# A change to a kernel

A Trainium2 kernel in Tile. Each change is traced through the code before it is run; then its result is given, and at the end why.

## The inputs

From the reference program:

~~~python
D_MODEL = 1024
BATCH = 1
SEQ = 256
DEPTH = 2
MIX_WIDTH = D_MODEL
GM_HEADS = 4
GM_WIDTH = MIX_WIDTH // 2
GM_HEAD_DIM = GM_WIDTH // GM_HEADS
GM_CHUNK = 128
GLA_HEADS = 4
GLA_WIDTH = MIX_WIDTH - GM_WIDTH
GLA_DV = GLA_WIDTH // GLA_HEADS
GLA_KEY_WIDTH = GLA_WIDTH // 2
GLA_DK = GLA_KEY_WIDTH // GLA_HEADS
GLA_GATE_RANK = 16
GLA_TAU = 16.0
GLA_CHUNK = 64
IN_COLS = 2 * GM_WIDTH + 2 * GLA_KEY_WIDTH + 2 * GLA_WIDTH + GLA_GATE_RANK
D_FF = 2816
N_EXPERTS = 8
TOP_K = 2
D_FF_EXPERT = 3584
N_DENSE = (DEPTH + 1) // 2
N_MOE = DEPTH // 2
LN_EPS = 1e-5
RMS_EPS = 1e-6
DEEPNORM_ALPHA = (2 * DEPTH) ** 0.25
DEEPNORM_BETA = (8 * DEPTH) ** -0.25
kernel_name = 'hybrid_gmlp_gla_deepnorm_moe'
_drawn_inputs = setup_inputs
def setup_inputs(seed: int = 0) -> dict:
    key = jax.random.key(seed)
    ks = jax.random.split(key, 22)
    nrm = jax.random.normal
    f32 = jnp.float32
    D = D_MODEL
    return {
        'x': nrm(ks[0], (BATCH, SEQ, D), f32),
        'w_in': nrm(ks[1], (DEPTH, D, IN_COLS), f32) * D ** -0.5,
        'gm_ws': nrm(ks[2], (DEPTH, GM_HEADS, GM_CHUNK, GM_CHUNK), f32) * GM_CHUNK ** -0.5,
        'gm_bs': 1.0 + 0.1 * nrm(ks[3], (DEPTH, GM_HEADS, GM_CHUNK), f32),
        'gm_ln_g': 1.0 + 0.1 * nrm(ks[4], (DEPTH, GM_WIDTH), f32),
        'gm_ln_b': 0.02 * nrm(ks[5], (DEPTH, GM_WIDTH), f32),
        'gla_wa2': nrm(ks[6], (DEPTH, GLA_GATE_RANK, GLA_KEY_WIDTH), f32) * GLA_GATE_RANK ** -0.5,
        'gla_ba': 0.1 * nrm(ks[7], (DEPTH, GLA_KEY_WIDTH), f32),
        'gla_norm_g': 1.0 + 0.1 * nrm(ks[8], (DEPTH, GLA_WIDTH), f32),
        'w_out': nrm(ks[9], (DEPTH, MIX_WIDTH, D), f32) * MIX_WIDTH ** -0.5 * DEEPNORM_BETA,
        'ln_mix_g': 1.0 + 0.1 * nrm(ks[10], (DEPTH, D), f32),
        'ln_mix_b': 0.02 * nrm(ks[11], (DEPTH, D), f32),
        'ffn_w_gate': nrm(ks[12], (N_DENSE, D, D_FF), f32) * D ** -0.5,
        'ffn_w_up': nrm(ks[13], (N_DENSE, D, D_FF), f32) * D ** -0.5,
        'ffn_w_down': nrm(ks[14], (N_DENSE, D_FF, D), f32) * D_FF ** -0.5 * DEEPNORM_BETA,
        'router_w': nrm(ks[15], (N_MOE, D, N_EXPERTS), f32) * D ** -0.5,
        'exp_w_gate': nrm(ks[16], (N_MOE, N_EXPERTS, D, D_FF_EXPERT), f32) * D ** -0.5,
        'exp_w_up': nrm(ks[17], (N_MOE, N_EXPERTS, D, D_FF_EXPERT), f32) * D ** -0.5,
        'exp_w_down': nrm(ks[18], (N_MOE, N_EXPERTS, D_FF_EXPERT, D), f32) * D_FF_EXPERT ** -0.5 * DEEPNORM_BETA,
        'ln_ffn_g': 1.0 + 0.1 * nrm(ks[19], (DEPTH, D), f32),
        'ln_ffn_b': 0.02 * nrm(ks[20], (DEPTH, D), f32),
    }
def setup_inputs(seed=0):
    import zlib
    import numpy as np
    out = dict(_drawn_inputs(seed))
    spreads = {}
    factors = {'gm_ln_b': 8.0, 'gla_ba': 5.099}
    for name, (base, spread) in spreads.items():
        noise = np.random.default_rng([zlib.crc32(name.encode()), seed]).standard_normal(out[name].shape)
        drawn = base * np.exp(spread * noise) if base else spread * noise
        out[name] = __import__('jax').numpy.asarray(drawn.astype(out[name].dtype))
    for name, factor in factors.items():
        out[name] = (out[name] * factor).astype(out[name].dtype)
    return out
~~~

## The kernel

This version passes the check below. Parts that the changes do not touch are left out, as marked.

~~~python
from contextlib import ExitStack
import concourse.bass as bass
import concourse.tile as tile
from concourse import mybir
from concourse.masks import make_identity
from concourse._compat import with_exitstack
F32 = mybir.dt.float32
F32R = mybir.dt.float32r
I32 = mybir.dt.int32
AF = mybir.ActivationFunctionType
ALU = mybir.AluOpType
AX = mybir.AxisListType
P = 128
D = 1024
KT = D // P
DEPTH = 2
H = 4
FF = 2816
FE = 3584
NE = 8
ALPHA = float((2 * DEPTH) ** 0.25)
LN_EPS = 1e-5
RMS_EPS = 1e-6
TAU = 16.0
NS = 15
NR = 6
NC = 3
NQ = 5
LEAD = 18
LEAD_E = 8
@with_exitstack
def trunk(ctx: ExitStack, tc: tile.TileContext, x, w_in, gm_ws, gm_bs, gm_ln_g, gm_ln_b, gla_wa2, gla_ba,
          gla_norm_g, w_out, ln_mix_g, ln_mix_b, ffn_g, ffn_u, ffn_d, router_w, exp_g, exp_u, exp_d,
          ln_ffn_g, ln_ffn_b, out):
    nc = tc.nc
    x = x[0]
    out = out[0]
    const = ctx.enter_context(tc.tile_pool(name="const", bufs=1))
    wt = ctx.enter_context(tc.tile_pool(name="wt", bufs=1))
    act = ctx.enter_context(tc.tile_pool(name="act", bufs=2))
    ps_y = ctx.enter_context(tc.tile_pool(name="psy", bufs=4, space=bass.MemoryType.PSUM))
    ps_w = ctx.enter_context(tc.tile_pool(name="psw", bufs=4, space=bass.MemoryType.PSUM))
    def f4(name, dt=F32, shape=(P, D)):
        return act.tile(list(shape), dt, tag="f4", name=name, bufs=2)
    def s2(name, dt=F32, shape=(P, 512)):
        return act.tile(list(shape), dt, tag="s2", name=name, bufs=13)
    def s1(name, dt=F32, shape=(P, 256)):
        return act.tile(list(shape), dt, tag="s1", name=name, bufs=8)
    def tiny(name, n, dt=F32):
        return act.tile([P, n], dt, tag="tiny", name=name, bufs=16, padded_shape=[P, 32])
    def psy(name, shape=(P, 512), dt=F32):
        return ps_y.tile(list(shape), dt, tag="y", name=name)
    def psw(name, shape=(P, 512), dt=F32):
        return ps_w.tile(list(shape), dt, tag="w", name=name)
    ctx.enter_context(tc.manual_schedule())
    xf = [f4(f"xin{tb}") for tb in range(2)]
    nc.sync.dma_start(xf[0], x[0:P, :])
    warm = const.tile([P, 1], F32, name="warm")
    nc.vector.memset(warm, 0.0)
    nc.scalar.activation(warm, warm, AF.Gelu)
    ident = const.tile([P, P], F32, name="ident")
    make_identity(nc, ident)
    tri = const.tile([P, P], F32, name="tri")
    nc.gpsimd.memset(tri, 1.0 / TAU)
    nc.gpsimd.affine_select(tri, tri, pattern=[[1, P]], compare_op=ALU.is_ge, fill=0.0, base=0,
                            channel_multiplier=-1)
    nc.gpsimd.memset(tri[0:64, 64:128], 0.0)
    suf = const.tile([P, P], F32, name="suf")
    nc.gpsimd.memset(suf, 1.0 / TAU)
    nc.gpsimd.affine_select(suf, suf, pattern=[[-1, P]], compare_op=ALU.is_ge, fill=0.0, base=-1,
                            channel_multiplier=1)
    nc.gpsimd.memset(suf[64:128, 0:64], 0.0)
    cmask = const.tile([P, 2], F32, name="cmask")
    nc.gpsimd.memset(cmask, 0.0)
    nc.gpsimd.memset(cmask[0:64, 0:1], 1.0)
    nc.gpsimd.memset(cmask[64:128, 1:2], 1.0)
    tri_r = const.tile([P, P], F32R, name="tri_r")
    nc.vector.tensor_copy(tri_r, tri)
    suf_r = const.tile([P, P], F32R, name="suf_r")
    nc.vector.tensor_copy(suf_r, suf)
    cind_r = const.tile([P, 2], F32R, name="cind_r")
    nc.vector.tensor_scalar(cind_r, cmask, 1.0 / TAU, None, op0=ALU.mult)
    mask_i = tri.bitcast(I32)
    mhalf = const.tile([P, 4], F32, name="mhalf")
    nc.gpsimd.memset(mhalf, -0.5)
    qbd = []
    scT = []
    for tb in range(2):
        t = const.tile([P, 2, 2, P], F32, name=f"qbd{tb}")
        nc.gpsimd.memset(t, 0.0)
        qbd.append(t)
        t = const.tile([P, H, P], F32, name=f"scT{tb}")
        nc.gpsimd.memset(t, 0.0)
        scT.append(t)
    idle = list(range(NS))
    class Stream:
        def __init__(self):
            self.plan, self.index, self.parts, self.raw, self.held = [], {}, {}, {}, {}
            self.loaded = self.split = self.freed = 0
            self.hold = False
            self.now = self.at = 0
            self.lead, self.reserve = LEAD, NR
        def add(self, key, src, a, b, pieces=1, ticks=4):
            self.index[key] = len(self.plan)
            self.plan.append((src, a, b, pieces, self.at))
            self.at += ticks
        def cols(self, key, w, c0, n, pieces=(1, 1), ticks=None):
            v = w[:, c0:c0 + n].rearrange("(k p) n -> p k n", p=P)
            kk = 2048 // n
            for u in range(KT // kk):
                self.add((*key, u), v[:, u * kk:u * kk + kk, :], kk, n, pieces[u], ticks or kk)
        def rows(self, key, w, r0, ticks=4):
            self.add(key, w[r0:r0 + 256, :].rearrange("(k p) n -> p k n", p=P), 2, D, 1, ticks)
        def slot(self, name, dt, a, b):
            n = idle.pop(0)
            t = wt.tile([P, 2048], dt, tag=f"w{n}", name=name)
            return t[:, 0:a * b].rearrange("p (a b) -> p a b", a=a), n
        def load(self):
            i = self.loaded
            src, a, b, pieces, _ = self.plan[i]
            self.raw[i] = r, _ = self.slot(f"r{i}", F32, a, b)
            n = a // pieces
            for q in range(0, a, n):
                nc.sync.dma_start(r[:, q:q + n, :], src[:, q:q + n, :])
            self.loaded += 1
        def convert(self):
            for _ in self.converting():
                pass
        def converting(self):
            i = self.split
            src, a, b, pieces, _ = self.plan[i]
            if i == self.loaded:
                self.load()
            r, slot = self.raw.pop(i)
            h, sh = self.slot(f"h{i}", F32R, a, b)
            l, sl = self.slot(f"l{i}", F32R, a, b)
            n = a // pieces
            for q in range(0, a, n):
                split(h[:, q:q + n, :], l[:, q:q + n, :], r[:, q:q + n, :])
                yield
            idle.append(slot)
            self.parts[i] = h, l
            self.held[i] = sh, sl
            self.split += 1
        def pump(self, most=100, lead=None):
            lead = lead or self.lead
            while True:
                while self.loaded < len(self.plan) and (
                        len(idle) > 1 + max(0, self.freed + self.reserve - self.split)):
                    self.load()
                if not most or self.split == len(self.plan) or len(idle) < 2:
                    break
                if self.plan[self.split][4] > self.now + lead:
                    break
                self.convert()
                most -= 1
        def get(self, key):
            i = self.index[key]
            while self.split <= i:
                self.convert()
            return self.parts[i]
        def free(self, key):
            assert self.index[key] == self.freed, (key, self.index[key], self.freed)
            self.parts.pop(self.freed)
            idle.extend(self.held.pop(self.freed))
            self.freed += 1
    W = Stream()
    class Task:
        def __init__(self, gen):
            self.gen, self.wait, self.over = gen, 0, False
            side.append(self)
            self.step()
        def step(self):
            try:
                self.wait = next(self.gen)
            except StopIteration:
                self.over = True
        def finish(self):
            while not self.over:
                self.step()
    side = []
    def tick(n=1):
        for _ in range(n):
            for t in list(side):
                if not t.over:
                    t.wait -= 1
                    if t.wait <= 0:
                        t.step()
            side[:] = [t for t in side if not t.over]
            W.now += 1
            W.pump(0 if W.hold else 100)
    def mm3(ps, xh, xl, wh, wl, start, stop):
        nc.tensor.matmul(ps, xh, wh, start=start, stop=False)
        nc.tensor.matmul(ps, xh, wl, start=False, stop=False)
        nc.tensor.matmul(ps, xl, wh, start=False, stop=stop)
    def split(dst_h, dst_l, src):
        nc.scalar.activation(dst_h, src, AF.Copy)
        nc.vector.tensor_tensor(dst_l, src, dst_h.bitcast(F32), op=ALU.subtract)
    def bcast(v, n):
        return v.rearrange("(o n) -> o n", o=1).broadcast_to([P, n])
    def load_gb(g, b, nm):
        r = []
        for v, n in ((g, "g"), (b, "b")):
            r.append([])
            for hf in range(2):
                t = s2(f"{n}{nm}{hf}")
                nc.gpsimd.dma_start(t, bcast(v[hf * 512:hf * 512 + 512], 512))
                r[-1].append(t)
        return r
    def rsqrt(dst, src, eps, n):
        nc.vector.tensor_scalar(dst, src, eps, None, op0=ALU.add)
        nc.gpsimd.tensor_tensor(dst, dst, mhalf[:, 0:n], op=ALU.pow)
    def norm(y, st, gt, bt, nm):
        mv = tiny(f"mv{nm}", 2)
        nc.vector.bn_aggr(mv, st)
        rs = tiny(f"rs{nm}", 1)
        rsqrt(rs, mv[:, 1:2], LN_EPS, 1)
        for hf in range(2):
            s = slice(hf * 512, hf * 512 + 512)
            nc.vector.scalar_tensor_tensor(y[:, s], y[:, s], mv[:, 0:1], gt[hf], op0=ALU.subtract, op1=ALU.mult)
            nc.vector.scalar_tensor_tensor(y[:, s], y[:, s], rs, bt[hf], op0=ALU.mult, op1=ALU.add)
    def to_T(tb, nm, xT):
        xh = act.tile([P, KT, P], F32R, tag="xh", name=f"xh{nm}{tb}")
        xl = act.tile([P, KT, P], F32R, tag="xl", name=f"xl{nm}{tb}")
        xT[tb] = xh, xl
        for hf in range(2):
            tp = psw(f"tp{nm}{tb}{hf}", (P, 4, P))
            for j in range(4):
                c = (hf * 4 + j) * P
                nc.tensor.transpose(tp[:, j, :], xf[tb][:, c:c + P], ident)
            split(xh[:, hf * 4:hf * 4 + 4, :], xl[:, hf * 4:hf * 4 + 4, :], tp)
            if hf == 0:
                yield 2
    def ln_T(py, tb, gb, nm, xT, lag, release):
        W.hold = True
        st = tiny(f"st{nm}{tb}", 12)
        for hf in range(2):
            s = slice(hf * 512, hf * 512 + 512)
# ... lines 239 to 248 left out
    def boundary(mm, py, gb, nm, xT, release=True):
        W.lead = 100
        mm(0)
        W.lead = LEAD
        t0 = Task(ln_T(py, 0, gb, nm, xT, 8, False))
        mm(1)
        t0.finish()
        return Task(ln_T(py, 1, gb, nm, xT, 10, release))
    def products(keys, xT, n, nm, done, ready=None, paired=False):
        if paired:
            for i, key in enumerate(keys):
                ps = [psw(f"{nm}{i}{tb}") for tb in range(2)]
                for u in range(2):
                    wh, wl = W.get((*key, u))
                    for tb in range(2):
                        xh, xl = xT[tb]
                        for j in range(4):
                            k = 4 * u + j
                            mm3(ps[tb], xh[:, k, :], xl[:, k, :], wh[:, j, :], wl[:, j, :], k == 0, k == KT - 1)
                            tick()
                        if u == 1:
                            done(i, tb, ps[tb])
                    W.free((*key, u))
            return
        for tb in range(2):
            if tb == 1 and ready is not None:
                ready.finish()
            for i, key in enumerate(keys):
                p = psw(f"{nm}{i}{tb}")
                kk = 2048 // n
                for u in range(KT // kk):
                    wh, wl = W.get((*key, u))
                    xh, xl = xT[tb]
                    for j in range(kk):
                        k = u * kk + j
                        mm3(p[:, 0:n], xh[:, k, :], xl[:, k, :], wh[:, j, :], wl[:, j, :], k == 0, k == KT - 1)
                        tick()
                    if tb == 1:
                        W.free((*key, u))
                done(i, tb, p)
    def transposed_parts(sg, nm, kt):
        tp = psw(f"th{nm}", (P, 4, P))
        for j in range(kt):
            nc.tensor.transpose(tp[:, j, :], sg[:, j * P:(j + 1) * P], ident)
        ch = act.tile([P, 4, P], F32R, tag="ch", name=f"ch{nm}", bufs=4)
        cl = act.tile([P, 4, P], F32R, tag="cl", name=f"cl{nm}", bufs=4)
        split(ch[:, 0:kt, :], cl[:, 0:kt, :], tp[:, 0:kt, :])
        return ch, cl
    def row_mm(py, key, ck, cl, first, last):
        wh, wl = W.get(key)
        for j in range(2):
            for hf in range(2):
                s = slice(hf * 512, hf * 512 + 512)
                mm3(py[hf], ck[:, j, :], cl[:, j, :], wh[:, j, s], wl[:, j, s], first and j == 0, last and j == 1)
            tick(2)
    wa_h, wa_l, wa2 = [], [], []
    stage = const.tile([P, P], F32, name="stage")
    nc.gpsimd.memset(stage, 0.0)
    cols = const.tile([P, H * DEPTH], F32, name="cols")
    def column_vectors():
        stp = psy("stp", (P, P))
        nc.tensor.transpose(stp, stage, ident)
        nc.vector.tensor_copy(cols, stp[:, 0:H * DEPTH])
    def bs_col(l, h):
        return cols[:, H * l + h:H * l + h + 1]
    def small_weights(l, queue, lag):
        t = s1(f"wa{l}", F32, (P, KT, 16))
        queue.dma_start(t, w_in[l, :, 2560:2576].rearrange("(k p) n -> p k n", p=P))
        t2 = const.tile([17, 256], F32, name=f"wa2_{l}")
        queue.dma_start(t2[0:16, :], gla_wa2[l])
        queue.dma_start(t2[16:17, :], gla_ba[l:l + 1, :])
        th = const.tile([P, KT, 16], F32R, name=f"wah{l}")
        tl = const.tile([P, KT, 16], F32R, name=f"wal{l}")
        yield lag
        split(th, tl, t)
        wa_h.append(th)
        wa_l.append(tl)
        wa2.append(t2)
    rw_h = const.tile([P, KT, NE], F32R, name="rw_h")
    rw_l = const.tile([P, KT, NE], F32R, name="rw_l")
    def router_weights():
        t = s1("rw", F32, (P, KT, NE))
        nc.gpsimd.dma_start(t, router_w[0].rearrange("(k p) n -> p k n", p=P))
        yield 40
        split(rw_h, rw_l, t)
    def mixer_plan(l):
        if l == 0:
            W.cols(("qk", l), w_in[l], 1024, 512, (4, 2), 8)
            W.cols(("v", l), w_in[l], 1536, 512, ticks=8)
        else:
            W.cols(("qk", l), w_in[l], 1024, 512)
            W.cols(("v", l), w_in[l], 1536, 512)
            W.at += 16
        W.cols(("gv", l), w_in[l], 512, 512)
        W.cols(("gu", l), w_in[l], 0, 512)
        W.at += 16
        W.cols(("og", l), w_in[l], 2048, 512)
        W.at += 8
        W.rows(("wo", l, 0), w_out[l], 0, 8)
        for u in range(1, 4):
            W.rows(("wo", l, u), w_out[l], u * 256)
        W.at += 12
    def mixer_small(l, queue):
        gmg = s2(f"gmg{l}")
        gmb = s2(f"gmb{l}")
        wsn = s2(f"wsn{l}", F32, (P, H, P))
        ngb = s2(f"ngb{l}")
        queue.dma_start(gmg, bcast(gm_ln_g[l], 512))
        queue.dma_start(gmb, bcast(gm_ln_b[l], 512))
        queue.dma_start(wsn, gm_ws[l].rearrange("h t s -> t h s"))
        queue.dma_start(ngb, bcast(gla_norm_g[l], 512))
        nc.gpsimd.affine_select(wsn, wsn, pattern=[[0, H], [-1, P]], compare_op=ALU.is_ge, fill=0.0, base=0,
                                channel_multiplier=1)
        return gmg, gmb, wsn, ngb
    def mixer(l, xT, small, ready, nxT):
        gmg, gmb, wsn, ngb = small
        wsT = s2(f"wsT{l}", F32, (P, H, P))
        pms = [None, None]
        cat = [[None, None], [None, None]]
        tasks = {}
        def gated(i, tb, p):
            if i == 0:
                tasks["gv", tb] = Task(gated_v(tb, p))
            else:
                tasks["gu", tb] = Task(gated_u(tb, p))
        def gated_v(tb, p):
            gv = s2(f"gv{l}{tb}")
            nc.scalar.activation(gv, p, AF.Gelu)
            st = tiny(f"gst{l}{tb}", 24)
            mv = tiny(f"gmv{l}{tb}", 8)
            rs = tiny(f"grs{l}{tb}", 4)
            for h in range(H):
                nc.vector.bn_stats(st[:, h * 6:h * 6 + 6], gv[:, h * P:(h + 1) * P])
# ... lines 382 to 407 left out
        def gated_u(tb, p):
            gu = s2(f"gu{l}{tb}")
            nc.scalar.activation(gu, p, AF.Gelu)
            yield 5
            tasks["gv", tb].finish()
            for h in range(H):
                s = slice(h * P, (h + 1) * P)
                nc.vector.scalar_tensor_tensor(gu[:, s], pms[tb][:, h, :], bs_col(l, h), gu[:, s],
                                               op0=ALU.add, op1=ALU.mult)
            yield 4
            cat[tb][0] = transposed_parts(gu, f"a{l}{tb}", 4)
# ... lines 419 to 421 left out
        def attend(i, tb, p):
            if i == 0:
                pqk[tb] = p
            else:
                vs[tb] = s2(f"v{l}{tb}")
                nc.scalar.activation(vs[tb], p, AF.Copy)
        def attention():
            yield 5 if l else 14
            z = psy(f"z{l}", (P, 2, 256))
            for tb in range(2):
# ... lines 432 to 436 left out
                pa = psy(f"pa{l}{tb}", (16, P))
                for k in range(KT):
                    mm3(pa, wa_h[l][:, k, :], wa_l[l][:, k, :], xh[:, k, :], xl[:, k, :], k == 0, k == KT - 1)
                aT = s1(f"aT{l}{tb}", F32, (17, P))
                nc.gpsimd.memset(aT, 1.0)
                nc.vector.tensor_copy(aT[0:16, :], pa)
                yield 5
                nc.tensor.matmul(z[:, tb, :], aT, wa2[l], start=True, stop=True)
            e = s2(f"e{l}", F32, (P, 2, 256))
            la = s2(f"la{l}", F32, (P, 2, 256))
            lh = s2(f"lh{l}", F32R, (P, 2, 256))
            ll = s2(f"ll{l}", F32R, (P, 2, 256))
            nc.scalar.activation(e, z, AF.Abs)
            nc.scalar.activation(e, e, AF.Exp, scale=-1.0)
# ... lines 451 to 456 left out
            for tb in range(2):
                pb = psy(f"pb{l}{tb}")
                for i, m in enumerate((tri_r, suf_r)):
                    o = pb[:, i * 256:i * 256 + 256]
                    nc.tensor.matmul(o, m, lh[:, tb, :], start=True, stop=False)
                    nc.tensor.matmul(o, m, ll[:, tb, :], start=False, stop=True)
                for p in range(2):
                    o = pd[:, tb, p * 2:p * 2 + 2]
                    nc.tensor.matmul(o, lh[:, tb, p * P:p * P + P], cind_r, start=True, stop=False)
                    nc.tensor.matmul(o, ll[:, tb, p * P:p * P + P], cind_r, start=False, stop=True)
                ebs = s2(f"ebs{l}{tb}")
                nc.scalar.activation(ebs, pb, AF.Exp)
                einv = s1(f"einv{l}{tb}")
                nc.scalar.activation(einv, pb[:, 0:256], AF.Exp, scale=-1.0)
                ebss.append(ebs)
                einvs.append(einv)
            dec = tiny(f"dec{l}", 8)
            nc.scalar.activation(dec, pd.rearrange("p a b -> p (a b)"), AF.Exp)
            yield 3
            qks, kdms, kTs = [], [], []
            for tb in range(2):
                ebs = ebss[tb]
                qk = s2(f"qkd{l}{tb}")
                nc.vector.scalar_tensor_tensor(qk[:, 0:256], pqk[tb][:, 0:256], 0.125, ebs[:, 0:256],
                                               op0=ALU.mult, op1=ALU.mult)
                nc.vector.tensor_tensor(qk[:, 256:512], pqk[tb][:, 256:512], einvs[tb], op=ALU.mult)
                kdm = s2(f"kdm{l}{tb}", F32, (P, 2, 256))
                for c in range(2):
                    if tb == 1 and c == 1:
# ... lines 486 to 490 left out
            for tb in range(2):
                yield 4
                pt = psy(f"qkT{l}{tb}")
                for j in range(4):
                    nc.tensor.transpose(pt[:, j * P:(j + 1) * P], qks[tb][:, j * P:(j + 1) * P], ident)
                kT = s1(f"kT{l}{tb}", F32, (P, 2, P))
                nc.scalar.activation(kT.rearrange("p a b -> p (a b)"), pt[:, 256:512], AF.Copy)
                for hh in range(2):
                    r = slice(64 * hh, 64 * hh + 64)
                    nc.scalar.activation(qbd[tb][r, :, hh, :], pt[r, 0:256].rearrange("p (a b) -> p a b", a=2),
                                         AF.Copy)
                kTs.append(kT)
            S = [None] * 4
            for c in range(3):
                tb = c // 2
                pk = psy(f"kv{l}{c}", (P, 2, 256))
                for p in range(2):
                    nc.tensor.matmul(pk[:, p, :], kdms[tb][:, c % 2, p * P:p * P + P],
                                     vs[tb][:, p * 256:p * 256 + 256], start=True, stop=True)
                s = s1(f"S{l}{c}", F32, (P, 2, P))
                for hh in range(2):
                    r = slice(64 * hh, 64 * hh + 64)
# ... lines 513 to 517 left out
                            nc.vector.scalar_tensor_tensor(s[r, p, :], S[c][r, p, :], dec[r, d:d + 1],
                                                           pk[r, p, hh * P:hh * P + P], op0=ALU.mult, op1=ALU.add)
                S[c + 1] = s
                yield 2
            for tb in range(2):
                psc = psy(f"sc{l}{tb}", (P, H, P))
                for p in range(2):
                    nc.tensor.matmul(psc[:, 2 * p:2 * p + 2, :], kTs[tb][:, p, :], qbd[tb][:, p, :, :],
                                     start=True, stop=True)
                nc.vector.copy_predicated(scT[tb], mask_i.unsqueeze(1).to_broadcast([P, H, P]), psc)
            for tb in range(2):
                yield 3
                po = psy(f"o{l}{tb}", (P, H, P))
                for h in range(H):
                    p, hh = divmod(h, 2)
                    for c in (2 * tb, 2 * tb + 1):
                        r = slice(64 * (c % 2), 64 * (c % 2) + 64)
                        nc.tensor.matmul(po[r, h, :], scT[tb][:, h, r], vs[tb][:, h * P:(h + 1) * P], start=True,
                                         stop=c == 0)
                        if c > 0:
                            nc.tensor.matmul(po[r, h, :], qbd[tb][:, p, hh, r], S[c][:, p, :], start=False, stop=True)
                sq = s2(f"sq{l}{tb}", F32, (P, H, P))
                nc.scalar.activation(sq, po, AF.Square)
                ms = tiny(f"ms{l}{tb}", 4)
                nc.vector.tensor_reduce(ms, sq, axis=AX.X, op=ALU.add)
                nc.vector.tensor_scalar(ms, ms, 1.0 / P, RMS_EPS, op0=ALU.mult, op1=ALU.add)
                nc.gpsimd.tensor_tensor(ms, ms, mhalf, op=ALU.pow)
                on = s2(f"on{l}{tb}", F32, (P, H, P))
                for h in range(H):
                    nc.vector.scalar_tensor_tensor(on[:, h, :], po[:, h, :], ms[:, h:h + 1],
                                                   ngb[:, h * P:(h + 1) * P], op0=ALU.mult, op1=ALU.mult)
                ons[tb] = on
        def out_gate(i, tb, p):
            tasks["og", tb] = Task(gate_o(tb, p))
        def gate_o(tb, p):
            sg = s2(f"sg{l}{tb}")
            nc.scalar.activation(sg, p, AF.Silu)
            tasks["att"].finish()
            nc.vector.tensor_tensor(sg, ons[tb].rearrange("p a b -> p (a b)"), sg, op=ALU.mult)
            yield 3
            cat[tb][1] = transposed_parts(sg, f"b{l}{tb}", 4)
        tasks["att"] = Task(attention())
        products([("qk", l), ("v", l)], xT, 512, f"qv{l}", attend, ready, l == 0)
        products([("gv", l), ("gu", l)], xT, 512, f"gm{l}", gated)
        products([("og", l)], xT, 512, f"og{l}", out_gate)
        gb = load_gb(ln_mix_g[l], ln_mix_b[l], f"mix{l}")
        py = [[psy(f"wo{l}{tb}{hf}") for hf in range(2)] for tb in range(2)]
        def out_mm(u, tb):
            tasks["gu", tb].finish()
            if u >= 2:
                tasks["og", tb].finish()
            ch, cl = cat[tb][u // 2]
            s = slice(2 * (u % 2), 2 * (u % 2) + 2)
            row_mm(py[tb], ("wo", l, u), ch[:, s, :], cl[:, s, :], u == 0, u == 3)
            if tb == 1:
                W.free(("wo", l, u))
        out_mm(0, 0)
        out_mm(0, 1)
        return boundary(lambda tb: [out_mm(u, tb) for u in (1, 2, 3)], py, gb, f"m{l}", nxT,
                        l + 1 < DEPTH)
    def hidden(pg, pu, nm, n):
        sg = s2(f"sg{nm}")
        nc.scalar.activation(sg[:, 0:n], pg[:, 0:n], AF.Silu)
        nc.vector.tensor_tensor(sg[:, 0:n], pu[:, 0:n], sg[:, 0:n], op=ALU.mult)
        return sg
    GROUPS = [(c, min(512, FF - c)) for c in range(0, FF, 512)]
    def ffn_plan():
        for g, (c0, n) in enumerate(GROUPS):
            W.cols(("fg", g), ffn_g[0], c0, n)
            W.cols(("fu", g), ffn_u[0], c0, n)
            W.at += 16
            if 0 < g < len(GROUPS) - 1:
                for u in range(2):
                    W.rows(("fd", 2 * g - 2 + u), ffn_d[0], ((g - 1) * 2 + u) * 256, 8)
        for u in range(FF // 256 - 3, FF // 256):
            W.rows(("fd", u), ffn_d[0], u * 256)
        W.at += 12
    def ffn(xT, ready, nxT, between):
        nu = FF // 256
        py = [[psy(f"fy{tb}{hf}") for hf in range(2)] for tb in range(2)]
        hT = {}
        def down(u, tb):
            if (u // 2, tb, 0) in hT:
                hT[u // 2, tb, 0].finish()
            ch, cl = hT[u // 2, tb]
            s = slice(2 * (u % 2), 2 * (u % 2) + 2)
            row_mm(py[tb], ("fd", u), ch[:, s, :], cl[:, s, :], u == 0, u == nu - 1)
            if tb == 1:
                W.free(("fd", u))
        for g, (c0, n) in enumerate(GROUPS):
            pgs = {}
            def finish(tb, pu, g=g, n=n):
                sg = hidden(pgs[tb], pu, f"f{g}{tb}", n)
                yield 4
                hT[g, tb] = transposed_parts(sg, f"f{g}{tb}", n // P)
            def done(i, tb, p):
                if i == 0:
                    pgs[tb] = p
                else:
                    hT[g, tb, 0] = Task(finish(tb, p))
            products([("fg", g), ("fu", g)], xT, n, f"f{g}", done, ready if g == 0 else None)
            if g in between:
                between[g]()
            if 0 < g < len(GROUPS) - 1:
                for u in (2 * g - 2, 2 * g - 1):
                    for tb in range(2):
                        down(u, tb)
        gb = load_gb(ln_ffn_g[0], ln_ffn_b[0], "ffn0")
        return boundary(lambda tb: [down(u, tb) for u in range(nu - 3, nu)], py, gb, "f", nxT)
    NG = FE // 512
    def moe_plan():
        for e in range(NE):
            for g in range(NG):
                W.cols(("eg", e, g), exp_g[0, e], g * 512, 512)
                W.cols(("eu", e, g), exp_u[0, e], g * 512, 512)
                if e + g == 0:
                    W.at += 16
                if e + g:
                    pe, pg = (e, g - 1) if g else (e - 1, NG - 1)
                    for u in range(2):
                        W.rows(("ed", pe, pg, u), exp_d[0, pe], (pg * 2 + u) * 256)
        for u in range(2):
            W.rows(("ed", NE - 1, NG - 1, u), exp_d[0, NE - 1], ((NG - 1) * 2 + u) * 256)
    def moe_constants():
        iota = const.tile([P, P], F32, name="iota")
        nc.gpsimd.iota(iota, pattern=[[1, P]], base=0, channel_multiplier=0, allow_small_or_imprecise_dtypes=True)
        pri = const.tile([P, NE], F32, name="pri")
        nc.gpsimd.iota(pri, pattern=[[-1, NE]], base=NE, channel_multiplier=0, allow_small_or_imprecise_dtypes=True)
        ut = const.tile([P, P], F32, name="ut")
        nc.gpsimd.memset(ut, 1.0)
        nc.gpsimd.affine_select(ut, ut, pattern=[[1, P]], compare_op=ALU.is_ge, fill=0.0, base=-1,
                                channel_multiplier=-1)
        ones = const.tile([P, P], F32, name="ones")
        nc.gpsimd.memset(ones, 1.0)
        ecst = const.tile([P, 2], F32, name="ecst")
        nc.gpsimd.memset(ecst, 2.718281828459045)
        return iota, pri, ut, ones, ecst
    def moe(xT, ready, consts):
        iota, pri, ut, ones, ecst = consts
        lg = const.tile([P, 2, NE], F32, name="lg")
        plt = psy("plt", (P, 2, NE))
        lTs = []
        def logits(tb):
            xh, xl = xT[tb]
            pl = psy(f"lg{tb}", (NE, P))
            for k in range(KT):
                mm3(pl, rw_h[:, k, :], rw_l[:, k, :], xh[:, k, :], xl[:, k, :], k == 0, k == KT - 1)
            lT = s1(f"lT{tb}", F32, (NE, P))
            nc.scalar.activation(lT, pl, AF.Copy)
            lTs.append(lT)
        def bc(t):
            return t.to_broadcast([P, 2, NE])
        pri_b = pri.unsqueeze(1).to_broadcast([P, 2, NE])
        def first_max(src, nm):
            m = const.tile([P, 2, 1], F32, name=f"m{nm}")
            nc.vector.tensor_reduce(m, src, axis=AX.X, op=ALU.max)
            q = const.tile([P, 2, NE], F32, name=f"q{nm}")
            nc.vector.tensor_tensor(q, src, bc(m), op=ALU.is_equal)
            nc.vector.tensor_tensor(q, q, pri_b, op=ALU.mult)
            r = const.tile([P, 2, 1], F32, name=f"r{nm}")
            nc.vector.tensor_reduce(r, q, axis=AX.X, op=ALU.max)
            nc.vector.tensor_tensor(q, q, bc(r), op=ALU.is_equal)
            return m, q
        sel = const.tile([P, 2, NE], F32, name="sel")
        rk = const.tile([P, 2, NE], F32, name="rk")
        gates = const.tile([P, 2, NE], F32, name="gates")
        cnt_i = const.tile([P, 1], I32, name="cnt_i")
        x2 = [[None, None], [None, None]]
        def parts_of_x(tb):
            for part in range(2):
                x2[tb][part] = [s2(f"x2{part}{tb}{hf}", F32R) for hf in range(2)]
            for hf in range(2):
                split(x2[tb][0][hf], x2[tb][1][hf], xf[tb][:, hf * 512:hf * 512 + 512])
        def routing():
            yield 2
            logits(0)
            yield 14
            ready.finish()
            parts_of_x(0)
            logits(1)
            parts_of_x(1)
            yield 2
            for tb in range(2):
                nc.tensor.transpose(plt[:, tb, :], lTs[tb], ident[0:NE, 0:NE])
            nc.vector.tensor_copy(lg, plt)
            m1, oh1 = first_max(lg, "1")
            lg2 = const.tile([P, 2, NE], F32, name="lg2")
            nc.vector.scalar_tensor_tensor(lg2, oh1, -3.0e38, lg, op0=ALU.mult, op1=ALU.add)
            m2, oh2 = first_max(lg2, "2")
            nc.vector.tensor_tensor(sel, oh1, oh2, op=ALU.add)
            W.pump(1, 100)
            yield 6
            pr = psy("pr", (P, 2, NE))
            nc.tensor.matmul(pr[:, 0, :], ut, sel[:, 0, :], start=True, stop=True)
            nc.tensor.matmul(pr[:, 1, :], ut, sel[:, 1, :], start=True, stop=False)
            nc.tensor.matmul(pr[:, 1, :], ones, sel[:, 0, :], start=False, stop=True)
            pc = psy("pc", (P, NE))
            for tb in range(2):
                nc.tensor.matmul(pc, ones, sel[:, tb, :], start=tb == 0, stop=tb == 1)
# ... lines 717 to 724 left out
            cnt = const.tile([P, 1], F32, name="cnt")
            nc.vector.tensor_reduce(cnt, pc, axis=AX.X, op=ALU.max)
            nc.vector.tensor_copy(cnt_i, cnt)
            w12 = const.tile([P, 2, 2], F32, name="w12")
            dl = const.tile([P, 2], F32, name="dl")
# ... lines 730 to 739 left out
        class Expert:
            def __init__(self, nm, rank, gate):
                self.nm, self.rank, self.gate = nm, rank, gate
                self.hT = {}
            def one_hot(self):
                nm = self.nm
                self.oh = act.tile([P, 2, P], F32R, tag="oh", name=f"oh{nm}")
                for tb in range(2):
                    nc.vector.tensor_scalar(self.oh[:, tb, :], iota, self.rank(tb), None, op0=ALU.is_equal)
            def pick(self, p, src):
                for j in range(4):
                    n = 0
                    for tb in range(2):
                        for part in range(2):
                            nc.tensor.matmul(p[:, j, :], src(tb, part, j), self.oh[:, tb, :], start=n == 0,
                                             stop=n == 3)
                            n += 1
            def gather_from_scratch(self):
                self.one_hot()
                yield 4
                yield from self.gather()
            def gather(self):
# ... lines 762 to 765 left out
                self.pt = act.tile([P, 2, P], F32R, tag="pt", name=f"pt{nm}")
                nc.scalar.activation(self.pt, tp, AF.Copy)
                xh = act.tile([P, KT, P], F32R, tag="xh", name=f"exh{nm}")
                xl = act.tile([P, KT, P], F32R, tag="xl", name=f"exl{nm}")
# ... lines 770 to 776 left out
            def product(self, units, nm):
                xh, xl = self.x
                p = psw(nm)
                for u, ((wh, wl), free) in enumerate(units):
                    for j in range(4):
                        k = 4 * u + j
                        mm3(p, xh[:, k, :], xl[:, k, :], wh[:, j, :], wl[:, j, :], k == 0, k == KT - 1)
                        tick()
                    free()
                return p
            def finish(self, g, pg, pu):
                sg = hidden(pg, pu, f"e{self.nm}{g}", 512)
                yield 13
                self.hT[g] = transposed_parts(sg, f"e{self.nm}{g}", 4)
# ... lines 791 to 803 left out
            def scatter(self):
                yp = []
                for hf in range(2):
                    yh = act.tile([P, 512], F32R, tag="ch", name=f"yh{self.nm}{hf}", bufs=4)
                    yl = act.tile([P, 512], F32R, tag="cl", name=f"yl{self.nm}{hf}", bufs=4)
# ... lines 809 to 821 left out
        def stream(keys):
            for key in keys:
                yield W.get(key), lambda: W.free(key)
        experts = [Expert(str(e), lambda tb, e=e: rk[:, tb, e:e + 1], lambda tb, e=e: gates[:, tb, e:e + 1])
                   for e in range(NE)]
        pgs = {}
        first = [None, None]
        tasks = {}
        def first_done(i, tb, p):
            if i == 0:
                pgs[tb] = p
                return
            sg = hidden(pgs[tb], p, f"e0_{tb}", 512)
            first[tb] = s2(f"sh{tb}", F32R), s2(f"sl{tb}", F32R)
            split(*first[tb], sg)
        W.reserve = NQ
# ... lines 838 to 842 left out
        def first_hidden():
            yield 4
            p = psw("gh", (P, 4, P))
            experts[0].pick(p, lambda tb, part, j: first[tb][part][:, j * P:(j + 1) * P])
            ch = act.tile([P, 4, P], F32R, tag="ch", name="che0f", bufs=4)
            cl = act.tile([P, 4, P], F32R, tag="cl", name="cle0f", bufs=4)
            split(ch, cl, p)
            experts[0].hT[0] = ch, cl
        prev = (experts[0], 0)
        hidden_tasks = {}
        for e, ex in enumerate(experts):
            for g in range(NG):
# ... lines 855 to 870 left out
                hidden_tasks[e, g] = task
                if g == NG - 3 and e + 1 < NE:
                    tasks["gather", e + 1] = Task(experts[e + 1].gather_from_scratch())
        px, pgr = prev
        hidden_tasks[NE - 1, NG - 1].finish()
        px.down(pgr, stream([("ed", int(px.nm), pgr, u) for u in range(2)]))
        Task(px.scatter()).finish()
        most = nc.values_load(cnt_i[0:1, 0:1], min_val=0, max_val=2 * P)
        with tc.If(most > P):
            num = const.tile([P, 1], F32, name="num")
            nc.vector.memset(num, 0.0)
            eid = const.tile([P, NE], F32, name="eid")
            nc.vector.tensor_scalar(eid, pri, -1.0, float(NE), op0=ALU.mult, op1=ALU.add)
            with tc.For_i(0, NE) as ei:
                mine = tiny("mine", NE)
                nc.vector.tensor_scalar(mine, eid, num, None, op0=ALU.is_equal)
                rg = tiny("rg", 4)
                for i, t in enumerate((rk, gates)):
                    for tb in range(2):
                        pick = tiny(f"pick{i}{tb}", NE)
                        nc.vector.tensor_tensor(pick, t[:, tb, :], mine, op=ALU.mult)
                        nc.vector.tensor_reduce(rg[:, i * 2 + tb:i * 2 + tb + 1], pick, axis=AX.X, op=ALU.add)
                nc.vector.tensor_scalar(rg[:, 0:2], rg[:, 0:2], float(-P), None, op0=ALU.add)
                nc.vector.tensor_scalar(num, num, 1.0, None, op0=ALU.add)
                def w(t):
                    return t[0, bass.ds(ei, 1)].rearrange("o a b -> (o a) b")
                def units(plan):
                    own = Stream()
                    plan(own)
                    for key in list(own.index):
                        yield own.get(key), lambda: own.free(key)
                def cols_of(t, g):
                    return units(lambda o: o.cols((), w(t), g * 512, 512))
                def rows_of(g):
                    return units(lambda o: [o.rows((u,), w(exp_d), (g * 2 + u) * 256) for u in range(2)])
                ex = Expert("z", lambda tb: rg[:, tb:tb + 1], lambda tb: rg[:, 2 + tb:3 + tb])
                Task(ex.gather_from_scratch()).finish()
# ... lines 908 to 919 left out
    W.load()
    wa = small_weights(0, nc.sync, 0)
    next(wa)
    W.load()
    for l in range(DEPTH):
        nc.sync.dma_start(stage[H * l:H * l + H, :], gm_bs[l])
    small = mixer_small(0, nc.sync)
# ... lines 927 to 939 left out
    W.convert()
    for _ in wa:
        pass
    W.pump()
# ... lines 944 to 946 left out
    def small_of_1():
        small.append(mixer_small(1, nc.gpsimd))
# ... lines 949 to 956 left out
    for tb in range(2):
        st = tiny(f"stz{tb}", 12)
        for hf in range(2):
            nc.vector.bn_stats(st[:, hf * 6:hf * 6 + 6], xf[tb][:, hf * 512:hf * 512 + 512])
# ... lines 961 to 964 left out
_INS = ['x', 'w_in', 'gm_ws', 'gm_bs', 'gm_ln_g', 'gm_ln_b', 'gla_wa2', 'gla_ba', 'gla_norm_g', 'w_out',
        'ln_mix_g', 'ln_mix_b', 'ffn_w_gate', 'ffn_w_up', 'ffn_w_down', 'router_w', 'exp_w_gate', 'exp_w_up',
        'exp_w_down', 'ln_ffn_g', 'ln_ffn_b']
def kernel(**inputs):
# ... lines 969 to 973 left out
    for name in _INS:
        a = np.ascontiguousarray(inputs[name])
        arrays[f"in_{name}"] = a
        args.append(nc.dram_tensor(f"in_{name}", a.shape, mybir.dt.from_np(a.dtype), kind="ExternalInput").ap())
    args.append(nc.dram_tensor("out_0", (1, 256, D), F32, kind="ExternalOutput").ap())
    with tile.TileContext(nc) as tc:
        trunk(tc, *args)
    r = run_bass_kernel_spmd(nc, [arrays], core_ids=[0])
    return r.results[0]["out_0"]
~~~

## The check

Each version is built for the chip and then run in the instruction-level simulator with its race detector on. The run must end, and the outputs must be finite and agree with the reference within bounds. A version can fail by a data race, a semaphore race, a deadlock, NaN or inf, wrong values, a read of memory that it has not written, or a refusal by the build. The simulator fills memory that was never written with NaN and refuses most reads of bytes that still belong to an earlier tile. Tile gives a tile its slot at its first write; tiles of one tag take their slots in the order in which the code first writes them, while other ready work may be reordered; a deadlock over slots is found when the kernel is built.

## Change 1, to the kernel above

~~~diff
--- before.py
+++ after.py
@@ -22,10 +22,14 @@
 LN_EPS = 1e-5
 RMS_EPS = 1e-6
 TAU = 16.0
-NS = 15
+NS = 16
+NX = 2
 NR = 6
 NC = 3
 NQ = 5
+NB2 = 12
+NB1 = 7
+NBT = 15
 LEAD = 18
 LEAD_E = 8
 @with_exitstack
@@ -38,16 +42,18 @@
     const = ctx.enter_context(tc.tile_pool(name="const", bufs=1))
     wt = ctx.enter_context(tc.tile_pool(name="wt", bufs=1))
     act = ctx.enter_context(tc.tile_pool(name="act", bufs=2))
+    mix_only = ctx.enter_context(ExitStack())
+    mix = mix_only.enter_context(tc.tile_pool(name="mix", bufs=1))
     ps_y = ctx.enter_context(tc.tile_pool(name="psy", bufs=4, space=bass.MemoryType.PSUM))
     ps_w = ctx.enter_context(tc.tile_pool(name="psw", bufs=4, space=bass.MemoryType.PSUM))
     def f4(name, dt=F32, shape=(P, D)):
         return act.tile(list(shape), dt, tag="f4", name=name, bufs=2)
     def s2(name, dt=F32, shape=(P, 512)):
-        return act.tile(list(shape), dt, tag="s2", name=name, bufs=13)
+        return act.tile(list(shape), dt, tag="s2", name=name, bufs=NB2)
     def s1(name, dt=F32, shape=(P, 256)):
-        return act.tile(list(shape), dt, tag="s1", name=name, bufs=8)
+        return mix.tile(list(shape), dt, tag="s1", name=name, bufs=NB1)
     def tiny(name, n, dt=F32):
-        return act.tile([P, n], dt, tag="tiny", name=name, bufs=16, padded_shape=[P, 32])
+        return act.tile([P, n], dt, tag="tiny", name=name, bufs=NBT, padded_shape=[P, 32])
     def psy(name, shape=(P, 512), dt=F32):
         return ps_y.tile(list(shape), dt, tag="y", name=name)
     def psw(name, shape=(P, 512), dt=F32):
@@ -60,12 +66,12 @@
     nc.scalar.activation(warm, warm, AF.Gelu)
     ident = const.tile([P, P], F32, name="ident")
     make_identity(nc, ident)
-    tri = const.tile([P, P], F32, name="tri")
+    tri = s2("tri")[:, 0:P]
     nc.gpsimd.memset(tri, 1.0 / TAU)
     nc.gpsimd.affine_select(tri, tri, pattern=[[1, P]], compare_op=ALU.is_ge, fill=0.0, base=0,
                             channel_multiplier=-1)
     nc.gpsimd.memset(tri[0:64, 64:128], 0.0)
-    suf = const.tile([P, P], F32, name="suf")
+    suf = s2("suf")[:, 0:P]
     nc.gpsimd.memset(suf, 1.0 / TAU)
     nc.gpsimd.affine_select(suf, suf, pattern=[[-1, P]], compare_op=ALU.is_ge, fill=0.0, base=-1,
                             channel_multiplier=1)
@@ -74,25 +80,26 @@
     nc.gpsimd.memset(cmask, 0.0)
     nc.gpsimd.memset(cmask[0:64, 0:1], 1.0)
     nc.gpsimd.memset(cmask[64:128, 1:2], 1.0)
-    tri_r = const.tile([P, P], F32R, name="tri_r")
+    tri_r = mix.tile([P, P], F32R, name="tri_r")
     nc.vector.tensor_copy(tri_r, tri)
-    suf_r = const.tile([P, P], F32R, name="suf_r")
+    suf_r = mix.tile([P, P], F32R, name="suf_r")
     nc.vector.tensor_copy(suf_r, suf)
     cind_r = const.tile([P, 2], F32R, name="cind_r")
     nc.vector.tensor_scalar(cind_r, cmask, 1.0 / TAU, None, op0=ALU.mult)
-    mask_i = tri.bitcast(I32)
+    mask_i = tri_r.bitcast(I32)
     mhalf = const.tile([P, 4], F32, name="mhalf")
     nc.gpsimd.memset(mhalf, -0.5)
     qbd = []
     scT = []
     for tb in range(2):
-        t = const.tile([P, 2, 2, P], F32, name=f"qbd{tb}")
+        t = mix.tile([P, 2, 2, P], F32, name=f"qbd{tb}")
         nc.gpsimd.memset(t, 0.0)
         qbd.append(t)
-        t = const.tile([P, H, P], F32, name=f"scT{tb}")
+        t = mix.tile([P, H, P], F32, name=f"scT{tb}")
         nc.gpsimd.memset(t, 0.0)
         scT.append(t)
     idle = list(range(NS))
+    room = [wt] * NS
     class Stream:
         def __init__(self):
             self.plan, self.index, self.parts, self.raw, self.held = [], {}, {}, {}, {}
@@ -113,7 +120,7 @@
             self.add(key, w[r0:r0 + 256, :].rearrange("(k p) n -> p k n", p=P), 2, D, 1, ticks)
         def slot(self, name, dt, a, b):
             n = idle.pop(0)
-            t = wt.tile([P, 2048], dt, tag=f"w{n}", name=name)
+            t = room[n].tile([P, 2048], dt, tag=f"w{n}", name=name)
             return t[:, 0:a * b].rearrange("p (a b) -> p a b", a=a), n
         def load(self):
             i = self.loaded
@@ -312,13 +319,13 @@
     def bs_col(l, h):
         return cols[:, H * l + h:H * l + h + 1]
     def small_weights(l, queue, lag):
-        t = s1(f"wa{l}", F32, (P, KT, 16))
+        t = s2(f"wa{l}", F32, (P, KT, 16))
         queue.dma_start(t, w_in[l, :, 2560:2576].rearrange("(k p) n -> p k n", p=P))
-        t2 = const.tile([17, 256], F32, name=f"wa2_{l}")
+        t2 = mix.tile([17, 256], F32, tag="wa2", name=f"wa2_{l}")
         queue.dma_start(t2[0:16, :], gla_wa2[l])
         queue.dma_start(t2[16:17, :], gla_ba[l:l + 1, :])
-        th = const.tile([P, KT, 16], F32R, name=f"wah{l}")
-        tl = const.tile([P, KT, 16], F32R, name=f"wal{l}")
+        th = mix.tile([P, KT, 16], F32R, tag="wah", name=f"wah{l}")
+        tl = mix.tile([P, KT, 16], F32R, tag="wal", name=f"wal{l}")
         yield lag
         split(th, tl, t)
         wa_h.append(th)
@@ -327,7 +334,7 @@
     rw_h = const.tile([P, KT, NE], F32R, name="rw_h")
     rw_l = const.tile([P, KT, NE], F32R, name="rw_l")
     def router_weights():
-        t = s1("rw", F32, (P, KT, NE))
+        t = s2("rw", F32, (P, KT, NE))
         nc.gpsimd.dma_start(t, router_w[0].rearrange("(k p) n -> p k n", p=P))
         yield 40
         split(rw_h, rw_l, t)
@@ -560,6 +567,11 @@
         products([("qk", l), ("v", l)], xT, 512, f"qv{l}", attend, ready, l == 0)
         products([("gv", l), ("gu", l)], xT, 512, f"gm{l}", gated)
         products([("og", l)], xT, 512, f"og{l}", out_gate)
+        if l == DEPTH - 1:
+            mix_only.close()
+            more = ctx.enter_context(tc.tile_pool(name="more", bufs=1))
+            room.extend([more] * NX)
+            idle.extend(range(NS, NS + NX))
         gb = load_gb(ln_mix_g[l], ln_mix_b[l], f"mix{l}")
         py = [[psy(f"wo{l}{tb}{hf}") for hf in range(2)] for tb in range(2)]
         def out_mm(u, tb):
@@ -662,7 +674,7 @@
             pl = psy(f"lg{tb}", (NE, P))
             for k in range(KT):
                 mm3(pl, rw_h[:, k, :], rw_l[:, k, :], xh[:, k, :], xl[:, k, :], k == 0, k == KT - 1)
-            lT = s1(f"lT{tb}", F32, (NE, P))
+            lT = s2(f"lT{tb}", F32, (NE, P))
             nc.scalar.activation(lT, pl, AF.Copy)
             lTs.append(lT)
         def bc(t):
~~~

### Trace

1. The diff, in order.
 - Constants: `NS` 15 to 16, new `NX = 2`, `NB2 = 12`, `NB1 = 7`, `NBT = 15`.
 - A pool `mix` on its own `ExitStack`, opened after `act`. Tag `s2` goes from 13 to 12 slots, `s1` from 8 to 7 and into `mix`, `tiny` from 16 to 15.
 - `tri` and `suf` become slices of `s2` tiles. `tri_r`, `suf_r`, `qbd`, `scT` move to `mix`. `mask_i` is taken from `tri_r`.
 - `room` names the pool of each weight slot, and `slot` uses it.
 - `wa`, `rw` and `lT` move from `s1` to `s2`. `wa2`, `wah`, `wal` share one `mix` slot per tag across layers.
 - In mixer 1, after the `og` products, `mix_only.close()`, then pool `more` and weight slots 16 and 17.

2. Mask. Is `tri_r.bitcast(I32)` the same predicate as `tri`? `nc.vector.tensor_copy(tri_r, tri)` copies 1/16 and 0. Both survive float32r exactly, so nonzero words stay nonzero and zeros stay zero. `copy_predicated` sees the same mask, and the writer precedes every read.

3. `tri` and `suf` as temporaries. The memsets and `affine_select` address `[:, 0:P]` (512 B of a 2 KiB slot), and `tri[0:64, 64:128]` lies inside. The last readers are the two `tensor_copy` instructions, so both slots come back in the prologue.

4. Lifetime of `mix`. Does anything printed touch it after the close? `gate_o` runs `tasks["att"].finish()` when the first `og` product is done, so attention of layer 1 has been issued in full before the close. `s1` is printed for `aT`, `einv`, `kT` and `S` only, all in attention. Lines inside gather and scatter are left out and not guessed at. `mix` is the last SBUF pool opened, since the two later ones are PSUM, so closing it leaves the SBUF stack in order.

5. Size of `more` against `mix`. `more` is 2 x 8192 = 16384 B. `mix` is 7 x 1024 + 2 x 512 + 4 x 2048 + 1024 + 2 x 512 = 18432 B. The replacement fits in the vacated range.

6. SBUF total in bytes per partition, new version.
 - `wt`: 16 x 8192 = 131072.
 - `act`: `f4` 8192, `s2` 24576, `tiny` 1920, `xh`/`xl` 16384, `ch`/`cl` 16384, `oh`/`pt` 4096, together 71552.
 - `mix`: 18432.
 - `const`: `ident`, `stage`, `rw_h`/`rw_l`, `iota`, `ut`, `ones` 3072, and about 1 KiB of small printed tiles.
 - Sum near 225100. The old version by the same count is 1920 B less, near 223200. That is above the 208 KiB (212992 B) that the Trainium skill's SBUF page gives as usable after the descriptor scratch. The old version builds, so that reserve is not taken in full here. Against the active 224 KiB = 229376 B about 4.2 KiB is left, less what of that reserve is still taken. Left-out tiles could use some of it; the printed lines show no overflow.

7. Shared `wa2`, `wah`, `wal`. The layer 1 write must follow the layer 0 attention reads. `small_weights(0, ...)` is driven in the prologue. The layer 1 call is in a left-out part, so this stays open.

8. `s1` with 7 slots. Attention holds at most two `aT`, then two `einv`, then two `kT` and three `S`: five at the worst. This closes. The printed `tiny` users, a few per task, also stay well under 15.

9. `s2` in mixer 0. Around the decay products the live tiles are `gmg`, `gmb`, `ngb`, `wsn` or `wsT`, two `v`, `gv00`, and up to `ebs1`, `qkd0`, `kdm0`, `qkd1`, `kdm1`: 12. `gv` of the next product comes near tick 40, ahead of `ebs1` and `qkd0`. It is 12 without a shown excess; parts of attention are left out.

10. `s2` in the MoE start. Does 12 hold where 13 did?
 - `parts_of_x` writes `s2(f"x2{part}{tb}{hf}", F32R)` for 2 parts x 2 tb x 2 hf = 8 tiles. They hold the split of `xf` that each expert's gather needs, so they outlive expert 0. The gather's reading lines are left out, but `x2` has no other evident purpose.
 - `first_done` for `i == 1` writes `sg` in `hidden`, then `sh{tb}` and `sl{tb}`, then `split(*first[tb], sg)`.
 - Beyond the `split` that writes them, `sh0` and `sl0` are read only in `first_hidden`, by a `pick` that loops over both tb. They cannot be released before `sh1` and `sl1` exist.

11. Run by ticks, assuming the routing task starts with the first products (its start is left out). `routing` yields 2, runs `logits(0)` at tick 2 (`lT0`), and yields 14. At tick 16 it writes 4 `x2`, then `lT1`, then 4 more `x2`. The tb 0 products end at tick 16 with `sg`, `sh0`, `sl0`. Live: 8 `x2` + `lT0` + `lT1` + `sg` + `sh0` = 12, and `sl0` is the thirteenth. The `lT` tiles are freed only by the transposes at tick 18, issued later.

12. Could that first excess drain by itself, with PE reaching the transposes while DVE waits? Perhaps, if the weight parts needed up to there are already split. So the tb 1 step is taken too, where no `lT` is left. Live before it: 8 `x2` + `sh0` + `sl0` = 10. `hidden` writes `sg`: 11. `nc.scalar.activation(dst_h, src, AF.Copy)` writes `sh1`: 12. `nc.vector.tensor_tensor(dst_l, src, dst_h.bitcast(F32), ...)` writes `sl1`: 13. It is itself the last reader of `sg`, so `sg` cannot make room. `sh0` and `sl0` wait for `pick`, which waits for `sl1`, and the `x2` tiles wait for later gathers. With 13 slots this fitted exactly; with 12 it closes a cycle.

13. Does another placement of the routing escape? `pick` in `first_hidden` needs expert 0's `oh`, which comes from `rk`, computed after `logits(1)` and both `parts_of_x`. So all 8 `x2` and all 4 of `first` must be live together before `pick`. If `first` came wholly ahead of `x2`, then 4 + 8 = 12 and `lT0`, `lT1`, now also `s2`, make 14: `parts_of_x(1)` is written before the transposes that free them. That order overflows as well.

14. Weight slots. `idle.extend(range(NS, NS + NX))` gives 16 and 17, and `room` has 16 + 2 entries, so the indices are in range.

15. Weighing. The space total and the left-out layer 1 weight load are possibilities only. The `s2` demand of 13 against `NB2 = 12` at `split(*first[1], sg)` follows from printed lines and holds for either task order. A slot cycle is reported when the kernel is built, before any value is computed. The forecast is a deadlock over `s2` slots.

Verdict before the run: it deadlocks (chance of passing: 4 in 100).

### Result

The version deadlocked.

~~~text
DeadlockException: Deadlock detected!
Tile sl1_3505 (needed by I-3507, InstTensorTensor from kernel.py::205) is waiting for a slot of tag 's2' of pool 'act' (bufs=12); all of that tag's slots are held by sge0_1_3501, sh0_3346, sh1_3504, sl0_3347, x2000_3300, x2001_3301, x2010_3335, x2011_3336, x2100_3302, x2101_3303, x2110_3337, x2111_3338.
Tile r81_3584 (needed by I-3585, InstDMACopy from kernel.py::131) is waiting for a slot of tag 'w9' of pool 'wt' (bufs=1); all of that tag's slots are held by r69_3130.
If the tiles on a line above must be live at the same time, raise bufs= for their tag or give some of them another tag.
  line 991, in kernel: with tile.TileContext(nc) as tc:
~~~

## Trying a fix

Step 12 found it: `sl1_3505` waits in `act` tag `s2` (bufs=12) behind eight `x2` tiles, `sge0_1_3501`, `sh0_3346`, `sl0_3347` and `sh1_3504`. `NB2 = 12` set it off. The `r81_3584` line concerns `w9`, held by `r69_3130`. A thirteenth place is needed; `more` leaves 2048 B of `mix` unused.

~~~diff
--- before.py
+++ after.py
@@ -698,5 +698,7 @@
         def parts_of_x(tb):
             for part in range(2):
-                x2[tb][part] = [s2(f"x2{part}{tb}{hf}", F32R) for hf in range(2)]
+                x2[tb][part] = [room[NS].tile([P, 512], F32R, tag="x2", name="x2111")
+                                if part + tb + hf == 3 else s2(f"x2{part}{tb}{hf}", F32R)
+                                for hf in range(2)]
             for hf in range(2):
                 split(x2[tb][0][hf], x2[tb][1][hf], xf[tb][:, hf * 512:hf * 512 + 512])
~~~

Seven `x2` tiles stay in `s2`, so with `sg` and the four `first` tiles the count is 12. Step 11's mix with `lT0` and `lT1` is 12 too. `x2111` keeps its own slot while the experts need it. `more` becomes 18432 B, equal to `mix` by the printed count, so the peak should not rise. Left-out MoE tiles, likely including the last `load_gb`, and a second fault behind this one remain the risks. Chance of passing: 80 in 100.

The patched version passed the check.

The run confirms that twelve `s2` slots suffice once `x2111` lies in `more`; the patched version was not run on a chip. The patch cures the fault and keeps every line of the change. It gives up the 2048 B that `more` had left of `mix`. That `load_gb` likely comes late was a guess at left-out lines. That the peak stays unchanged rests on the printed count; of the space the run shows only that the pools fit.

## Why change 1 failed

The rule comes from the code: the DVE half of `split` writes the low part and reads both its source and the high part, so source, high and low tile must be live at once, on top of every tile with a later last reader that cannot run while the slot is waited for. Before the change, `bufs=13` in `s2` matched that demand exactly, and `lT0` and `lT1` lay in `s1`.

On a chip. The build stops while the instructions are being ordered, so no program exists and nothing reaches a chip.

The trace in hindsight. Step 12 decided it, and step 10 had named the tiles that outlive the split. Step 13 is false where it says "That order overflows as well": `first` (4) and `x2` (8) are 12 lasting tiles in 12 slots, and the transposes that release `lT0` and `lT1` need no `x2` tile, so they can drain if the weight parts that PE needs before them are already split. Step 15 repeats the error in "holds for either task order": the demand of 13 at `split(*first[1], sg)` arises only where the `x2` tiles are written before it, as they were here. The holders listed include `sl0` and no `lT`, so step 11's first excess did drain, as step 12 allowed. Step 9's mixer count of 12 fits with the message, which names only MoE tiles among the `s2` holders. Step 7 rested on left-out lines; the patched version keeps the shared `wa2`, `wah` and `wal` and passed in the simulator. Step 6's sums recount correctly, and the patched version, with 2048 B more in `more`, was built. Steps 10 and 11 assumed the left-out gather lines and task start.

To carry over. When a change lowers `bufs` of a shared tag or gives the tag more tiles, count at each instruction that first writes a tile of the tag, such as the halves of `split`, the tiles of that tag which it reads or writes together with every other one whose last reader comes later. Leave out only tiles whose last reader can run without the slot being waited for.
